# A change to a kernel

A Trainium2 kernel in raw Bass. Each change is traced through the code before it is run; then its result is given, and at the end why.

## The inputs

From the reference program:

~~~python
D_MODEL = 1024
BATCH = 1
SEQ = 256
DEPTH = 2
CTX_LEN = 256
GRID_W = 64
CONV_DIM = 512
CONV_K = 31
NA_HEADS = 8
HEAD_DIM = 64
NA_DIM = NA_HEADS * HEAD_DIM
NA_KH_MAX = 8
NA_KW = 16
ROPE_THETA = 10000.0
FFN_DIM = 2816
FFN_CONV_K = 3
N_BRANCH = 2
EPS = 1e-6
GLU_END = 2 * CONV_DIM
QKV_END = GLU_END + 3 * NA_DIM
IN_DIM = QKV_END + N_BRANCH * D_MODEL
N_META = 16
A_HEAD_DIM = 64
A_W = D_MODEL // 2
A_HEADS = A_W // A_HEAD_DIM
IDX_HEADS = 8
IDX_DIM = 64
TOPK_MAX = 256
B_HEAD_DIM = 64
B_HALF = B_HEAD_DIM // 2
B_W = D_MODEL // 4
B_HEADS = B_W // B_HEAD_DIM
C_HEAD_DIM = 64
C_W = D_MODEL // 4
C_HEADS = C_W // C_HEAD_DIM
RET_CHUNK = 128
ROPE_BASE = 10000.0
REL_BUCKETS = 32
REL_MAX_DIST = 128
D_FF = 4 * D_MODEL
Q_BLOCK = 128
IN_SIZES = (A_W, A_W, A_W, IDX_HEADS * IDX_DIM, IDX_DIM, IDX_HEADS, B_W, B_W, B_W, C_W, C_W, C_W, C_W)
IN_COLS = sum(IN_SIZES)
_first_inputs = second_inputs
_narrow_inputs = second_inputs
_drawn_inputs = setup_inputs
def setup_inputs(seed=0):
    out = dict(first_inputs(seed))
    for name, value in second_inputs(seed + 1).items():
        if name != "x":
            out[name + "_2"] = value
    return out
def setup_inputs(seed=0):
    import zlib
    import numpy as np
    out = dict(_drawn_inputs(seed))
    spreads = {}
    factors = {'na_rpb': 4.416, 'diff_lambda_2': 3.727}
    for name, (base, spread) in spreads.items():
        noise = np.random.default_rng([zlib.crc32(name.encode()), seed]).standard_normal(out[name].shape)
        drawn = base * np.exp(spread * noise) if base else spread * noise
        out[name] = jnp.asarray(drawn.astype(out[name].dtype))
    for name, factor in factors.items():
        out[name] = (out[name] * factor).astype(out[name].dtype)
    return out
~~~

## The kernel

This version passes the check below. Parts that the changes do not touch are left out, as marked.

~~~python
import math
from contextlib import ExitStack
import concourse.bass as bass
import numpy as np
from concourse import mybir
F32 = mybir.dt.float32
F32R = mybir.dt.float32r
ALU = mybir.AluOpType
ACT = mybir.ActivationFunctionType
AXX = mybir.AxisListType.X
P = 128
D = 1024
DC = D // P
SEQ = 256
CTX = 256
DEPTH = 2
# ... lines 17 to 19 left out
GRID_W = 64
CONV_C = 512 // P
# ... lines 22 to 24 left out
HD = 64
QC = HEADS * HD // P
FF_C = 2816 // P
RPB_PAD = 128
T_BOTH = SEQ + CTX
META = 16
T2 = SEQ + META
TOPK = 64
A_HEADS = 8
IDX_HEADS = 8
B_HEADS = 4
C_HEADS = 4
FF2_C = 4 * D // P
# ... lines 38 to 45 left out
ADA_RING = 8
# ... lines 47 to 68 left out
TAB = {}
# ... lines 70 to 74 left out
    TAB[_name] = (_n, _n + _w)
# ... lines 76 to 79 left out
def build(nc, A, out, marks):
# ... lines 81 to 83 left out
    seen = {}
    sems = {}
    counts = {}
    ctx = ExitStack()
    def sem(name):
        if name not in sems:
            sems[name] = ctx.enter_context(nc.semaphore(name))
            counts[name] = 0
        return sems[name]
    def done(name, key, by=1):
        s = sem(GROUP.get(name, name))
        counts[GROUP.get(name, name)] += by
        assert (name, key) not in seen, (name, key)
        seen[name, key] = counts[GROUP.get(name, name)]
        return s, by
    def again(name, n):
        counts[name] += n
    def after(name, key, plus=0):
        return sem(SAME.get(name, name)), marks.get((name, key), 1) + plus
    with ctx:
        top = [16512]
        def at(name, shape, dt, offset):
            t = nc.alloc_sbuf_tensor_at(name, [P, *shape], dt, offset=offset)
            return t[(slice(None),) * (len(shape) + 1)]
# ... lines 108 to 113 left out
        bank = [ctx.enter_context(nc.psum_tensor(f"bank{i}", [P, 512], F32)) for i in range(8)]
# ... lines 115 to 124 left out
        mod = sb("mod", [DEPTH, 6 * DC, 2])
        a1 = sb("a1", [DEPTH, DC, 2])
        a2 = sb("a2", [DEPTH, DC, 2])
# ... lines 128 to 134 stand in the diff
        top[0] += 12288
        rinv = at("rinv", [512], F32, work + 10240)
        p_x = at("p_x", [2, 512], F32, work)
        p_c = at("p_c", [2, 256], F32, work + 4096)
        pt_x = at("pt_x", [4, 256], F32, work + 6144)
        pt_c = at("pt_c", [2, 256], F32, work + 10240)
        up_a = at("up_a", [2, 512], F32, work)
# ... lines 142 to 149 stand in the diff
        pt1 = at("pt1", [2, 384], F32, work + 7360)
        relu2 = at("relu2", [2, N1 + N2], F32, work + 5184)
        x_at = top[0]
        X = sb("X", [DC, T_BOTH])
# ... lines 154 to 161 left out
        ffa = at("ffa", [FF_C, T_BOTH], F32, g_at)
# ... lines 163 to 167 left out
        V = sb("V", [4, 512])
# ... lines 169 to 180 left out
        u_hi = at("u_hi", [DC, T2], F32R, o)
        u_lo = at("u_lo", [DC, T2], F32R, o + DC * T2 * 4)
        H = at("H", [DC, T2], F32, o + 2 * DC * T2 * 4)
        decay0 = at("decay0", [4, T2], F32, o + 3 * DC * T2 * 4)
        assert 3 * DC * T2 * 4 + 4 * T2 * 4 <= 2 * DC * T_BOTH * 4
        tab2 = at("tab2", [2 * T2 + N1 + N2 + 4 * 384], F32, x_at)
        cos2, sin2, causal = tab2[:, 0:T2], tab2[:, T2:2 * T2], tab2[:, 2 * T2:2 * T2 + N1 + N2]
        decay1 = tab2[:, 2 * T2 + N1 + N2:].rearrange("p (h n) -> p h n", h=4)
# ... lines 189 to 195 left out
        ff2a = at("ff2a", [FF2_C, T2], F32, o)
# ... lines 197 to 203 left out
        wi_w = at("wi_w", [2, DC, 8], F32R, o)
        wi_r = at("wi_r", [DC, 8], F32, o + 512)
# ... lines 206 to 213 left out
        wis, lam = small[:, 32:48], small[:, 96:104]
# ... lines 215 to 218 left out
        by_offset = nc.dram_tensor("rpb_by_offset", (DEPTH, HEADS, 7, GRID_W, RPB_PAD), F32).ap()
        def par(layer, name, c=None, plus=0):
# ... lines 221 to 224 left out
        def par2(layer, name, c):
            return prm2[:, layer, PRM2[name][0] + c:PRM2[name][0] + c + 1]
        first = {}
        n = 0
        for kind, size in (("l1", L1_SLABS), ("l2", L2_SLABS)):
# ... lines 230 to 233 left out
        def streams(ap, layer, lo=0, hi=SEQ):
# ... lines 235 to 238 left out
        def parts(layer):
            return [(s, slice(s * SEQ, (s + 1) * SEQ)) for s in range(2 if layer == 0 else 1)]
        UNITS = [("a", h, 0) for h in range(A_HEADS)] + [("c", h, 0) for h in range(C_HEADS)]
        UNITS += [("b", h, c) for h in range(B_HEADS) for c in range(2)]
        N_UNITS = len(UNITS)
        def unit_steps(t, slab=None):
# ... lines 245 to 265 left out
        for st in L2_PLAN:
# ... lines 267 to 326 left out
            for q in range(reps * 8, N_SLABS):
                rest(q)
# ... lines 329 to 335 stand in the diff
                act.wait_ge(a, n + (0 if it is None else it * (8 // RING) * 16))
                if q >= RING:
                    act.wait_ge(sem("slab_used"), q - RING + 1 + (0 if it is None else it * 8))
                act.activation(w_hi[:, s, :], raw[:, s, :], ACT.Copy).then_inc(sem("w_hi_ready"), 1)
            def ahead(i):
                while nxt[0] <= min(i + RING - 1, N_SLABS - 1):
                    round_weights(nxt[0])
                    nxt[0] += 1
            def copy(dst, src, **kw):
                return act.activation(dst, src, ACT.Copy, **kw)
            tb = A["tables"]
# ... lines 347 to 356 left out
            for layer in range(DEPTH):
                for h in range(HEADS):
                    off = ((layer * HEADS + h) * 15 + 4) * RPB_PAD
                    src = bass.AP(A["rpb"].tensor, off, [[RPB_PAD, 7], [0, GRID_W], [1, RPB_PAD]])
# ... lines 361 to 368 left out
            def load_bias(layer, h):
                for t in range(2):
                    for r in range(2):
                        off = ((layer * HEADS + h) * 7 + 3 - (2 * t + r)) * GRID_W * RPB_PAD + GRID_W - 1
                        src = bass.AP(by_offset.tensor, off, [[RPB_PAD - 1, GRID_W], [GRID_W * RPB_PAD, 4], [1, GRID_W]])
                        act.dma_start(biash[r * GRID_W:(r + 1) * GRID_W, h % 2, t, :]
                                      .rearrange("p (a b) -> p a b", a=4), src)\
# ... lines 376 to 385 stand in the diff
                        act.wait_ge(*after("norm_summed" if summed else "norm_added", (tag, c - 2)))
                    dst = rinv[:, 0:T] if not summed and c == 0 else sq[:, c % 2, 0:T]
                    act.activation(dst, X_[:, c, 0:T], ACT.Square).then_inc(*done("norm_sq", (tag, c)))
                act.wait_ge(*after("norm_summed", (tag, DC - 1)))
                root(rinv[:, 0:T], aux[0][:, 0:T], "norm_root", tag)
            def norm_round(tag, hi, shift, streams_):
                for c in range(DC):
                    act.wait_ge(*after("normed", (tag, c)))
                    for st, cols in streams_:
# ... lines 395 to 398 left out
                        i.then_inc(*(done("norm_hi", (tag, c)) if st == streams_[-1][0] else done("norm_hi_part", (tag, c, st))))
            def network1(layer):
                T = n_tok(layer)
                first_slab = first["l1", layer]
                def shift(row):
                    return lambda c, st: mod[:, layer, row + c, st:st + 1]
# ... lines 405 to 411 stand in the diff
                ahead(first_slab)
                if layer == 0:
# ... lines 414 to 501 left out
                for c in range(CONV_C):
# ... lines 503 to 505 left out
                    copy(cv_hi[:, c, 0:T], sq[:, c % 2, 0:T]).then_inc(*done("conv_hi", (layer, c)))
                for m in range(DC):
                    ahead(s)
# ... lines 509 to 517 stand in the diff
                    for w, buf in enumerate((up_a, up_g)):
                        if it is None:
                            ahead(s + 2 * j + w)
                        else:
                            round_weights(nxt[0] + 2 * b + w, it)
                        act.wait_ge(sem("slab_used"), s + 2 * j + w + 1 + plus * 2)
                        if j >= 2 or it is not None:
                            act.wait_ge(sem("up_out"), base_up + j - 1 + plus)
                        cc = w * FF_C + j
                        wcol, bcol = par(layer, "fdw", 2 * FF_C + cc, plus), par(layer, "fdwb", cc, plus)
                        ps = lin[(2 * b + w) % 4]
                        act.activation(buf[:, b % 2, 0:T], ps[:, 0:T], ACT.Identity, bias=bcol, scale=wcol)\
                            .then_inc(*done("up_mid", (layer, j, w)))
                    act.wait_ge(sem("up_conv"), 2 * (base_up + j + 1) + plus * 2)
# ... lines 532 to 555 stand in the diff
                        act.dma_start(lamp[:, :], A["lam"][0:1, :].to_broadcast((P, P))).then_inc(*done("lam_in", 0, 16))
                        act.dma_start(decay0[0:16, :, :], tb[0:16, TAB["decay0"][0]:TAB["decay0"][1]]
                                      .rearrange("p (h n) -> p h n", h=4)).then_inc(*done("tab2_in", 0, 16))
                        nh = A_HEADS + B_HEADS
                        for r, (lo, n, off) in enumerate(((S1, N1, T2 - 1 - META), (S2, N2, T2 - 1 - META - P), (S0, N0, T2 - 1))):
                            act.dma_start(bias2[:, :, lo:lo + n],
                                          bass.AP(by_distance.tensor, off, [[VLEN - 1, P], [P * VLEN, nh], [1, n]]))\
# ... lines 563 to 572 stand in the diff
                    for b in range(8):
                        down(5 + b, b, it)
                nxt[0] = dn_first + 16
                again("down_hi", 8)
                down(FF_C - 1, 0)
            def network2(layer):
# ... lines 579 to 603 stand in the diff
                        c = k
                        ahead(s + L2_AT[step])
                        act.wait_ge(*after("chunk", (layer, "p2", c)))
                        ps = lin[l2_bank(step)][:, 0:T2]
                        if c >= GC:
                            act.activation(nt[:, c % 2, 0:T2], ps, ACT.Tanh, scale=0.5).then_inc(*done("p2_out", (layer, c)))
# ... lines 610 to 660 left out
                for c in range(4):
# ... lines 662 to 670 stand in the diff
                    if it is None:
                        ahead(s + j)
                    else:
                        round_weights(nxt[0] + b, it)
                    act.wait_ge(sem("slab_used"), s + j + 1 + plus)
                    if it is not None or j >= 2:
# ... lines 677 to 684 stand in the diff
                        ff1(8 + b, b, it)
# ... lines 686 to 704 stand in the diff
                with act.Fori(0, reps) as it:
                    for b in range(8):
                        ff2(7 + b, b, it)
                nxt[0] = f2 + reps * 8
                again("ff2_hi", 8 * (reps - 1))
                for j in range(7 + reps * 8, FF2_C):
                    ff2(j, j)
            for layer in range(DEPTH):
# ... lines 713 to 719 stand in the diff
            def claim(b):
                if b in readers:
                    pe.wait_ge(*after(*readers.pop(b)))
            def weights(i, it=None):
                pe.wait_ge(sem("w_lo_ready"), i + 1 + (0 if it is None else it * 8))
# ... lines 725 to 730 left out
            def chunk(i, b, T, a_hi, a_lo, key, reader, h_key=None):
                weights(i)
                claim(b)
                for k in range(DC):
                    if h_key:
                        pe.wait_ge(*after("norm_lo", (h_key, k)))
                    mm = three(bank[b][:, 0:T], i, k, a_hi[:, k, 0:T], a_lo[:, k, 0:T], k == 0, k == DC - 1)
# ... lines 738 to 740 left out
            def norm_sum(tag, T, summed=True):
                claim(4)
                if not summed:
                    pe.wait_ge(*after("norm_added", (tag, DC - 1)))
                    pe.matmul(aux[0][:, 0:T], ones_d, rinv[:, 0:T], start=True, stop=True)\
                        .then_inc(*done("norm_summed", (tag, DC - 1)))
                for c in range(DC if summed else 0):
                    pe.wait_ge(*after("norm_sq", (tag, c)))
                    pe.matmul(aux[0][:, 0:T], ones_d, sq[:, c % 2, 0:T], start=c == 0, stop=c == DC - 1)\
                        .then_inc(*done("norm_summed", (tag, c)))
                readers[4] = ("norm_root", tag)
            def ada_turn(u):
                pe.wait_ge(*after("ada_part_out", u))
                for j in range(4):
                    mm = pe.matmul(aux[2 + u % 2][:, 2 * j:2 * j + 2], ada_part[:, u % 2, j * P:(j + 1) * P], sel,
# ... lines 756 to 758 left out
            def ada(u):
                claim(6 + u % 2)
                for q in range(4):
                    a = 4 * u + q
                    pe.wait_ge(*ada_landed(a))
                    for j in range(2):
                        k = 2 * q + j
                        g = 32 * (k % 4)
                        mm = pe.matmul(aux[2 + u % 2][g:g + 32, :], cs[:, k, :], ada_raw[:, a % ADA_RING, j * 512:(j + 1) * 512],
                                       start=k < 4, stop=k >= 4, tile_position=(0, g))
                    mm.then_inc(*done("ada_slab_read", a))
                if u and u != ADA_FIRST:
                    ada_turn(u - 1)
                if u == ADA_FIRST - 1:
# ... lines 773 to 779 stand in the diff
                def ada_here(i):
# ... lines 781 to 862 left out
                def up(j, b, it=None):
                    plus = 0 if it is None else it * 4
                    for w in range(2):
                        i = s + 2 * j + w
                        weights(i, it)
                        bk = (2 * b + w) % 4
                        if it is None:
                            claim(bk)
                        else:
                            pe.wait_ge(sem("up_conv"), 2 * (FF_C * layer + j - 2) + w + 1 + plus * 2)
                        for k in range(DC):
                            if j == 0 and w == 0:
                                pe.wait_ge(*after("norm_lo", ((layer, 2), k)))
                            mm = three(bank[bk][:, 0:T], i, k, h_hi[:, k, 0:T], h_lo[:, k, 0:T], k == 0, k == DC - 1)
                        mm.then_inc(*done("slab_used", i))
                for j in range(2):
                    up(j, j)
                with pe.Fori(0, 5) as it:
                    for b in range(4):
# ... lines 882 to 905 stand in the diff
            def rope(layer, c):
                claim(5)
                src = qT[:, c, 0:SEQ] if c < QC else kT[:, c - QC, 0:SEQ]
                pe.wait_ge(*after("qk_out", (layer, c)))
                pe.matmul(aux[1][:, 0:SEQ], perm1, src, start=True, stop=True).then_inc(*done("rope_turn", (layer, c)))
# ... lines 911 to 925 left out
            def turn(layer, h):
# ... lines 927 to 932 left out
                if layer == 0:
                    pe.wait_ge(*after("attn_prob", (layer, h, 3)))
                    for t in range(2):
                        for k in range(2):
                            mm = pe.transpose(aux[2][:, (2 * t + k) * P:(2 * t + k + 1) * P],
# ... lines 938 to 940 left out
            def values(layer, h):
# ... lines 942 to 945 left out
                for k in range(4):
                    mm = pe.matmul(aux[3][r, 0:SEQ], V[:, k, h * HD:(h + 1) * HD], pt_x[:, k, :],
                                   start=k == 0, stop=k == 3)
                if layer == 0:
                    for k in range(2):
                        mm = pe.matmul(aux[3][r, SEQ:T_BOTH], V[:, 2 + k, h * HD:(h + 1) * HD], pt_c[:, k, :],
                                       start=k == 0, stop=k == 1)
                mm.then_inc(*done("attn_pv", (layer, h)))
                readers[7] = ("attn_lo", (layer, h))
# ... lines 955 to 962 stand in the diff
                    if kind == "slab":
                        reader = ("p2_out", (layer, k)) if k < GC else ("gate2", (layer, k))
                        chunk(s + L2_AT[step], l2_bank(step), T2, u_hi, u_lo, (layer, "p2", k), reader,
# ... lines 966 to 1034 left out
                def ff1(j, b, it=None):
                    plus = 0 if it is None else it * 8
                    weights(s + j, it)
                    if it is None:
                        if j < 4:
                            claim(b % 4)
                        else:
                            pe.wait_ge(*after("ff1_out", (layer, j - 4)))
                    else:
                        pe.wait_ge(sem("ff1_out"), FF2_C * layer + j - 3 + plus)
                    for k in range(DC):
                        if j == 0:
                            pe.wait_ge(*after("norm_lo", ((layer, 4), k)))
                        mm = three(lin[b % 4][:, 0:T2], s + j, k, u_hi[:, k, :], u_lo[:, k, :], k == 0, k == DC - 1)
                    mm.then_inc(*done("slab_used", s + j))
                for j in range(8):
                    ff1(j, j)
                with pe.Fori(0, 3) as it:
                    for b in range(8):
# ... lines 1054 to 1076 stand in the diff
            def rope2(layer, c):
                claim(5)
# ... lines 1079 to 1133 left out
            for b, (lo, hi) in enumerate(((0, 512), (512, VLEN))):
                mm = pe.matmul(lin[b][0:12, 0:hi - lo], relb[0:32, :], oneh[0:32, 0, lo:hi], start=True, stop=True)
            mm.then_inc(*done("vec_made", 0))
            readers[0] = readers[1] = ("vec_ready", 0)
            pe.wait_ge(*after("const_in", 1))
            pe.wait_ge(*after("c_silu", 0))
            for layer in range(DEPTH):
# ... lines 1141 to 1147 stand in the diff
                return dve.tensor_tensor(o, a, b, op)
            def ts(o, a, s1, op0, s2=None, op1=None):
# ... lines 1150 to 1158 left out
            def norm_add(tag, c, T):
                dve.wait_ge(*after("norm_sq", (tag, c)))
                if c > 1:
                    dve.wait_ge(*after("norm_added", (tag, c - 1)))
                tt(rinv[:, 0:T], rinv[:, 0:T], sq[:, c % 2, 0:T], ALU.add).then_inc(*done("norm_added", (tag, c)))
            def norm(tag, X_, T, hi, lo, scale, shift, streams_):
                inverse(rinv[:, 0:T], "norm_root", "norm_rinv", tag)
                def rest(c):
                    dve.wait_ge(*after("norm_hi", (tag, c)))
                    for st, cols in streams_:
                        h = hi[:, c, cols].bitcast(F32)
                        if shift is None:
                            i = tt(lo[:, c, cols], nb[:, c % 4, cols], h, ALU.subtract)
                        else:
                            i = stt(lo[:, c, cols], nb[:, c % 4, cols], shift(c, st), h, ALU.add, ALU.subtract)
                        i.then_inc(*(done("norm_lo", (tag, c)) if st == streams_[-1][0] else done("norm_lo_part", (tag, c))))
                for c in range(DC):
                    if c >= 4:
                        dve.wait_ge(*after("norm_lo", (tag, c - 4)))
                    for st, cols in streams_:
                        i = stt(nb[:, c % 4, cols], X_[:, c, cols], scale(c, st), rinv[:, cols], ALU.mult, ALU.mult)
                        i.then_inc(*(done("normed", (tag, c)) if st == streams_[-1][0] else done("normed_part", (tag, c))))
                    if c >= 2:
                        rest(c - 2)
                rest(DC - 2)
                rest(DC - 1)
# ... lines 1185 to 1217 left out
            def network1(layer):
# ... lines 1219 to 1359 left out
                def up(j, b, it=None):
                    plus = 0 if it is None else it * 4
                    for w, buf in enumerate((up_a, up_g)):
                        cc = w * FF_C + j
                        ps = streams(lin[(2 * b + w) % 4], layer)
                        acc = streams(buf[:, b % 2, :], layer)
                        dve.wait_ge(sem("up_mid"), 2 * (base + j) + w + 1 + plus * 2)
                        for t, (o, i) in ((0, (slice(1, SEQ), slice(0, SEQ - 1))), (2, (slice(0, SEQ - 1), slice(1, SEQ)))):
                            wcol = par(layer, "fdw", t * 2 * FF_C + cc, plus)
                            ins = stt(acc[:, :, o], ps[:, :, i], wcol, acc[:, :, o], ALU.mult, ALU.add)
                            if t == 0:
                                ins.then_inc(*done("up_left", (layer, j, w)))
                                dve.wait_ge(sem("up_left"), 2 * (base + j) + w + 1 + plus * 2)
                            else:
                                ins.then_inc(*done("up_conv", (layer, j, w)))
                    dve.wait_ge(sem("up_tanh"), base + j + 1 + plus)
                    t_ = up_t[:, b % 2, 0:T]
                    stt(t_, t_, 1.0, up_g[:, b % 2, 0:T], ALU.add, ALU.mult).then_inc(*done("up_silu", (layer, j)))
# ... lines 1378 to 1410 stand in the diff
                dve.wait_ge(*after("rope2_turn", (layer, c)))
                tt(nt[:, c % 2, 0:T2], aux[1][:, 0:T2], sin2, ALU.mult).then_inc(*done("rope2_part", (layer, c)))
                tt(src, src, cos2, ALU.mult).then_inc(*done("rope2_cos", (layer, c)))
                dve.wait_ge(*after("rope2_part", (layer, c)))
                dve.wait_ge(*after("rope2_cos", (layer, c)))
                tt(src, src, nt[:, c % 2, 0:T2], ALU.add).then_inc(*done("rope2_out", (layer, c)))
# ... lines 1417 to 1461 left out
            def network2(layer):
                if layer == 0:
                    inverse(rinv[:, 0:SEQ], "norm_root", "norm_rinv", ("fin", 1))
                    dve.wait_ge(*after("const2_in", 1))
                    for c in range(DC):
# ... lines 1467 to 1472 stand in the diff
                        dve.wait_ge(*after("lam_sum", (layer, 0)))
                    dve.tensor_tensor_reduce(small[:, 64:96], lamp[:, 64 * j:64 * j + 32], lamp[:, 64 * j + 32:64 * j + 64],
                                             1.0, 0.0, ALU.mult, ALU.add, lam[:, j:j + 1])\
                        .then_inc(*done("lam_sum", (layer, j)))
                lam_i = lambda_init(layer)
                dve.wait_ge(*after("lam_exp", layer))
                tt(lam[:, 4:5], lam[:, 3:4], lam[:, 2:3], ALU.subtract).then_inc(*done("lam_part", (layer, 2)))
                dve.wait_ge(*after("lam_part", (layer, 2)))
                ts(lam[:, 5:6], lam[:, 4:5], lam_i, ALU.subtract).then_inc(*done("lam_part", (layer, 3)))
                a = PRM2["dnorm"][0]
                ts(prm2[:, layer, a:a + 1], prm2[:, layer, a:a + 1], 1.0 - lam_i, ALU.mult).then_inc(*done("lam_part", (layer, 4)))
                a = PRM2["rnorm"][0]
# ... lines 1485 to 1494 stand in the diff
                        dve.wait_ge(*after("wi_made", layer))
                        ts(wis, aux[2][:, 0:16], IDX_HEADS ** -0.5 * 64 ** -0.5, ALU.mult).then_inc(*done("wi_out", layer))
                        if layer == 0:
                            dve.wait_ge(*after("tab2_in", 1))
                        dve.wait_ge(*after("wi_out", layer))
                    elif kind == "index":
                        h = k
                        dve.wait_ge(*after("index_relu", (layer, h)))
                        for t, (lo, n) in enumerate(((S1, N1), (S2, N2))):
                            w = wis[:, 8 * t + h:8 * t + h + 1]
                            src = relu2[:, h % 2, lo:lo + n]
# ... lines 1506 to 1536 left out
                        rope2(layer, QB - 1)
                    elif kind == "S":
# ... lines 1539 to 1545 stand in the diff
                        tt(o_lo[r, h // 2, :], aux[3][r, 0:T2], o_hi[r, h // 2, :].bitcast(F32), ALU.subtract)\
# ... lines 1547 to 1571 left out
                base = FF2_C * layer
                def ff1(j, b, it=None):
                    plus = 0 if it is None else it * 8
                    dve.wait_ge(sem("ff1_relu"), base + j + 1 + plus)
# ... lines 1576 to 1604 stand in the diff
                i.then_inc(*(done("vec_ready", 0) if b else done("vec_part", 0)))
# ... lines 1606 to 1705 left out
        at = {"qa": 0, "ka": 512, "va": 1024, "qi": 1536, "ki": 2048, "qb": 2120, "kb": 2376, "vb": 2632,
              "qc": 2888, "kc": 3144, "vc": 3400, "gc": 3656}
# ... lines 1708 to 1766 left out
    nc, again = emit(marks)
# ... lines 1768 to 1770 left out
~~~

## The check

Each version is built for the chip and then run in the instruction-level simulator with its race detector on. The run must end, and the outputs must be finite and agree with the reference within bounds. A version can fail by a data race, a semaphore race, a deadlock, NaN or inf, wrong values, a read of memory that it has not written, or a refusal by the build. The simulator fills memory that was never written with NaN and refuses most reads of bytes that still belong to an earlier tile. The race detector takes semaphore waits and drains, with what follows from them, as order. Queue order serves between TensorE's matmuls and transposes, except in the row-tile case below; on another engine it does not order a compute instruction's write after an earlier compute instruction's read, whatever the distance. It also counts as data races, when nothing orders them, two engines on one PSUM bank and 32-partition quadrant, reads included; two matmuls from different row tiles of one tiling mode into one bank and quadrant; and two Pool instructions in which different Q7 cores both read or both write the same 16 partitions, the cores being counted from each operand's start partition. A wait on an engine's compute instruction covers its earlier compute instructions. Most reads of SBUF or PSUM bytes last written under another tensor's name are refused, padding included.

## Change 1, to the kernel above

~~~diff
--- before.py
+++ after.py
@@ -128,7 +128,9 @@
         gh = sb("gh", [DEPTH, 2, DC, 2])
         small = sb("small", [128])
         eps = sb("eps", [8])
+        sq_at = top[0]
         sq = sb("sq", [2, 512])
+        nb_at = top[0]
         nb = sb("nb", [4, 512])
         nt, nr = nb[:, 0:2, :], nb[:, 2:4, :]
         work = top[0]
@@ -142,8 +144,8 @@
         up_g = at("up_g", [2, 512], F32, work + 4096)
         up_t = at("up_t", [2, 512], F32, work + 8192)
         glu_t = at("glu_t", [2, 512], F32, work)
-        dn_hi = at("dn_hi", [2, 512], F32R, work)
-        dn_lo = at("dn_lo", [2, 512], F32R, work + 4096)
+        dn_hi = at("dn_hi", [2, 512], F32R, sq_at)
+        dn_lo = at("dn_lo", [2, 512], F32R, nb_at)
         ada_part = at("ada_part", [2, 512], F32, work + 4096)
         p2 = at("p2", [3, S_ALL], F32, work)
         pt0 = at("pt0", [2, T2], F32, work + 5184)
@@ -329,7 +331,6 @@
         @block.scalar
         def _(act):
             nxt = [0]
-            summed_slab = [0]
             def round_weights(q, it=None):
                 i, s = q, q % RING
                 a, n = landed(i)
@@ -376,10 +377,10 @@
                             .then_inc(*done(f"bias_in{h % 2}", (layer, h, t, r), 16))
             def root(dst, mean, name, key):
                 act.activation(dst, mean, ACT.Sqrt, bias=eps[:, 0:1]).then_inc(*done(name, key))
-            def norm(tag, X_, T, k_ready, summed=True):
+            def norm(tag, X_, T, k_ready, summed=True, slab=None):
                 for c in range(DC):
-                    if not summed:
-                        ahead(summed_slab[0] + c)
+                    if slab is not None:
+                        ahead(slab + c)
                     if k_ready:
                         act.wait_ge(*after(*k_ready(c)))
                     if c >= (2 if summed else 3):
@@ -405,7 +406,7 @@
                 if layer == 0:
                     act.wait_ge(*after("x_in", 0))
                     act.wait_ge(*after("eps_set", 0))
-                norm((layer, 1), X, T_BOTH, None if layer == 0 else lambda c: ("down_out", (layer - 1, c)))
+                norm((layer, 1), X, T_BOTH, None if layer == 0 else lambda c: ("down_out", (layer - 1, c)), layer == 0)
                 if layer == 0:
                     for u in range(ADA_FIRST):
                         ada_copy(u)
@@ -509,9 +510,8 @@
                     act.wait_ge(*after("merged", (layer, m)))
                     copy(y_hi[:, m, 0:T], nr[:, m % 2, 0:T]).then_inc(*done("merge_hi", (layer, m)))
                     s += 1
-                summed_slab[0] = s
                 s += DC
-                norm((layer, 2), X, T, lambda c: ("mix_out", (layer, c)), summed=False)
+                norm((layer, 2), X, T, lambda c: ("mix_out", (layer, c)), False, s - DC)
                 norm_round((layer, 2), h_hi, shift(3 * DC), parts(layer))
                 def up(j, b, it=None):
                     plus = 0 if it is None else it * 4
@@ -532,24 +532,17 @@
                     act.activation(up_t[:, b % 2, 0:T], up_g[:, b % 2, 0:T], ACT.Tanh)\
                         .then_inc(*done("up_tanh", (layer, j)))
                 base_up = FF_C * layer
-                for j in range(2):
-                    up(j, j)
-                up_first = nxt[0]
-                with act.Fori(0, 5) as it:
-                    for b in range(4):
-                        up(2 + b, b, it)
-                nxt[0] = up_first + 40
-                again("up_mid", 4 * 2 * 4)
-                again("up_tanh", 4 * 4)
-                s += 2 * FF_C
+                s_down = s + 2 * FF_C
                 def down(j, b, it=None):
                     plus = 0 if it is None else it * 8
                     if it is not None or j >= 2:
-                        act.wait_ge(sem("slab_used"), s + j - 1 + plus)
+                        act.wait_ge(sem("slab_used"), s_down + j - 1 + plus)
                     src = ffa[:, j, 0:T] if it is None else ffa[:, bass.ds(j + plus, 1), 0:T].rearrange("p a t -> p (a t)")
-                    if j == 0:
+                    if j < 2:
+                        act.wait_ge(*after("up_out", (layer, j)))
+                    if j == 2:
                         act.wait_ge(*after("up_all", layer))
-                    if j == 1 and layer == DEPTH - 1:
+                    if j == 2 and layer == DEPTH - 1:
                         act.wait_ge(*after("vec_out", 0))
                         act.dma_start(H[:, :, 0:META], A["meta"]).then_inc(*done("meta_in", 0, 16))
                         act.dma_start(wi_r[:, :, :], A["wi"][0]).then_inc(*done("wi_in", 0, 16))
@@ -563,10 +556,25 @@
                                 .then_inc(*done("bias2_in", r, 16))
                     copy(dn_hi[:, j % 2, 0:T], src).then_inc(*done("down_hi", (layer, j)))
                     if it is None:
-                        ahead(s + j)
+                        if j >= 2:
+                            ahead(s_down + j)
                     else:
                         round_weights(nxt[0] + b, it)
-                for j in range(5):
+                for j in range(2):
+                    up(j, j)
+                for j in range(2):
+                    down(j, j)
+                up_first = nxt[0]
+                with act.Fori(0, 5) as it:
+                    for b in range(4):
+                        up(2 + b, b, it)
+                nxt[0] = up_first + 40
+                again("up_mid", 4 * 2 * 4)
+                again("up_tanh", 4 * 4)
+                s += 2 * FF_C
+                ahead(s)
+                ahead(s + 1)
+                for j in range(2, 5):
                     down(j, j)
                 dn_first = nxt[0]
                 with act.Fori(0, 2) as it:
@@ -579,25 +587,22 @@
                 s = first["l2", layer]
                 tag = ("n2", layer)
                 if layer == 0:
-                    norm(("fin", 1), X, SEQ, lambda c: ("down_out", (1, c)))
-                    for c in range(DC):
-                        act.wait_ge(*after("fin1", c))
-                    act.dma_start(tab2[:, :], tb[:, TAB["cos2"][0]:TAB["decay1"][1]]).then_inc(*done("tab2_in", 1, 16))
+                    norm(("fin", 1), X, SEQ, lambda c: ("down_out", (1, c)), False)
                     act.wait_ge(*after("meta_in", 0))
-                    act.wait_ge(*after("wi_in", 0))
                 else:
                     act.dma_start(lamp[:, :], A["lam"][layer:layer + 1, :].to_broadcast((P, P)))\
                         .then_inc(*done("lam_in", layer, 16))
-                    act.wait_ge(*after("ff2_out", (0, DC - 1)))
                     act.dma_start(wi_r[:, :, :], A["wi"][layer]).then_inc(*done("wi_in", layer, 16))
-                    act.wait_ge(*after("wi_in", layer))
-                act.wait_ge(*after("lam_sum", (layer, 1)))
-                act.activation(lam[:, 2:4], lam[:, 0:2], ACT.Exp).then_inc(*done("lam_exp", layer))
-                copy(wi_w[:, 0, :, :], wi_r[:, :, :]).then_inc(*done("wi_hi", layer))
-                norm((layer, 3), H, T2, None if layer == 0 else lambda c: ("ff2_out", (0, c)))
+                norm((layer, 3), H, T2, lambda c: ("fin1", c) if layer == 0 else ("ff2_out", (0, c)), layer == 0)
+                if layer == 0:
+                    act.dma_start(tab2[:, :], tb[:, TAB["cos2"][0]:TAB["decay1"][1]]).then_inc(*done("tab2_in", 1, 16))
                 ahead(s)
                 both = [(0, slice(0, T2))]
                 norm_round((layer, 3), u_hi, None, both)
+                act.wait_ge(*after("wi_in", layer))
+                copy(wi_w[:, 0, :, :], wi_r[:, :, :]).then_inc(*done("wi_hi", layer))
+                act.wait_ge(*after("lam_sum", (layer, 1)))
+                act.activation(lam[:, 2:4], lam[:, 0:2], ACT.Exp).then_inc(*done("lam_exp", layer))
                 for step in L2_PLAN:
                     kind, k = step[0:2]
                     if kind == "slab":
@@ -662,9 +667,8 @@
                     act.wait_ge(*after("bc_normed", (layer, c)))
                     copy(o_hi[:, 4 + c, :], nr[:, c % 2, 0:T2]).then_inc(*done("bc_hi", (layer, c)))
                 s += L2_FRONT + 8
-                summed_slab[0] = s
+                norm((layer, 4), H, T2, lambda c: ("mix2_out", (layer, c)), False, s)
                 s += DC
-                norm((layer, 4), H, T2, lambda c: ("mix2_out", (layer, c)), summed=False)
                 norm_round((layer, 4), u_hi, None, both)
                 def ff1(j, b, it=None):
                     plus = 0 if it is None else it * 8
@@ -677,8 +681,26 @@
                         act.wait_ge(sem("ff1_out"), base + j - 1 + plus)
                     act.activation(up_t[:, b % 2, 0:T2], lin[b % 4][:, 0:T2], ACT.Relu).then_inc(*done("ff1_relu", (layer, j)))
                 base = FF2_C * layer
+                s_ff2 = s + FF2_C
+                def ff2(j, b, it=None):
+                    plus = 0 if it is None else it * 8
+                    if it is not None or j >= 2:
+                        act.wait_ge(sem("slab_used"), s_ff2 + j - 1 + plus)
+                    src = ff2a[:, j, :] if it is None else ff2a[:, bass.ds(j + plus, 1), :].rearrange("p a t -> p (a t)")
+                    if j < 2:
+                        act.wait_ge(*after("ff1_out", (layer, j)))
+                    if j == 2:
+                        act.wait_ge(*after("ff1_all", layer))
+                    copy(dn_hi[:, j % 2, 0:T2], src).then_inc(*done("ff2_hi", (layer, j)))
+                    if it is None:
+                        if j >= 2:
+                            ahead(s_ff2 + j)
+                    else:
+                        round_weights(nxt[0] + b, it)
                 for j in range(8):
                     ff1(j, j)
+                for j in range(2):
+                    ff2(j, j)
                 f1 = nxt[0]
                 with act.Fori(0, 3) as it:
                     for b in range(8):
@@ -686,19 +708,9 @@
                 nxt[0] = f1 + 24
                 again("ff1_relu", 16)
                 s += FF2_C
-                def ff2(j, b, it=None):
-                    plus = 0 if it is None else it * 8
-                    if it is not None or j >= 2:
-                        act.wait_ge(sem("slab_used"), s + j - 1 + plus)
-                    src = ff2a[:, j, :] if it is None else ff2a[:, bass.ds(j + plus, 1), :].rearrange("p a t -> p (a t)")
-                    if j == 0:
-                        act.wait_ge(*after("ff1_all", layer))
-                    copy(dn_hi[:, j % 2, 0:T2], src).then_inc(*done("ff2_hi", (layer, j)))
-                    if it is None:
-                        ahead(s + j)
-                    else:
-                        round_weights(nxt[0] + b, it)
-                for j in range(7):
+                ahead(s)
+                ahead(s + 1)
+                for j in range(2, 7):
                     ff2(j, j)
                 reps = 3 if layer == 0 else 2
                 f2 = nxt[0]
@@ -713,7 +725,7 @@
                 network1(layer)
             for layer in range(DEPTH):
                 network2(layer)
-            norm(("fin", 2), H, T2, lambda c: ("ff2_out", (1, c)))
+            norm(("fin", 2), H, T2, lambda c: ("ff2_out", (1, c)), False)
         @block.tensor
         def _(pe):
             readers = {}
@@ -773,7 +785,7 @@
                     ada_turn(u)
             def network1(layer):
                 T = n_tok(layer)
-                norm_sum((layer, 1), T_BOTH)
+                norm_sum((layer, 1), T_BOTH, summed=layer == 0)
                 if layer == 0:
                     for u in range(ADA_BUBBLE):
                         ada(u)
@@ -882,24 +894,30 @@
                         up(2 + b, b, it)
                 again("slab_used", 4 * 8)
                 s += 2 * FF_C
-                pe.wait_ge(*after("up_all", layer))
-                def down(j, b, it=None):
+                def down(j, ms, it=None):
                     plus = 0 if it is None else it * 8
                     weights(s + j, it)
                     pe.wait_ge(sem("down_lo"), FF_C * layer + j + 1 + plus)
-                    for m in range(DC):
+                    for m in ms:
                         if j == 0:
                             claim(m)
                         mm = three(bank[m][:, 0:T], s + j, m, dn_hi[:, j % 2, 0:T], dn_lo[:, j % 2, 0:T],
                                    j == 0, j == FF_C - 1)
-                    mm.then_inc(*done("slab_used", s + j))
-                for j in range(5):
-                    down(j, j)
+                        if j == FF_C - 1 and m < DC - 1:
+                            mm.then_inc(*done("down_sum", (layer, m)))
+                    return mm
+                down(0, range(4, DC))
+                down(1, range(4, DC))
+                pe.wait_ge(*after("up_all", layer))
+                down(0, range(4)).then_inc(*done("slab_used", s))
+                down(1, range(4)).then_inc(*done("slab_used", s + 1))
+                for j in range(2, 5):
+                    down(j, range(DC)).then_inc(*done("slab_used", s + j))
                 with pe.Fori(0, 2) as it:
                     for b in range(8):
-                        down(5 + b, b, it)
+                        down(5 + b, range(DC), it).then_inc(*done("slab_used", s + 5 + b))
                 again("slab_used", 8)
-                down(FF_C - 1, 0)
+                down(FF_C - 1, range(DC)).then_inc(*done("slab_used", s + FF_C - 1))
                 seen["chunk", (layer, "down")] = counts["slab_used"]
                 for m in range(DC):
                     readers[m] = ("down_out", (layer, m))
@@ -955,8 +973,8 @@
             def network2(layer):
                 s = first["l2", layer]
                 if layer == 0:
-                    norm_sum(("fin", 1), SEQ)
-                norm_sum((layer, 3), T2)
+                    norm_sum(("fin", 1), SEQ, summed=False)
+                norm_sum((layer, 3), T2, summed=layer == 0)
                 fresh = True
                 for step in L2_PLAN:
                     kind, k = step[0:2]
@@ -1054,23 +1072,29 @@
                         ff1(8 + b, b, it)
                 again("slab_used", 16)
                 s += FF2_C
-                pe.wait_ge(*after("ff1_all", layer))
-                def ff2(j, b, it=None):
+                def ff2(j, ms, it=None):
                     plus = 0 if it is None else it * 8
                     weights(s + j, it)
                     pe.wait_ge(sem("ff2_lo"), FF2_C * layer + j + 1 + plus)
-                    for m in range(DC):
+                    for m in ms:
                         if j == 0:
                             claim(m)
                         mm = three(bank[m][:, 0:T2], s + j, m, dn_hi[:, j % 2, 0:T2], dn_lo[:, j % 2, 0:T2], j == 0, j == FF2_C - 1)
-                    mm.then_inc(*done("slab_used", s + j))
-                for j in range(7):
-                    ff2(j, j)
+                        if j == FF2_C - 1 and m < DC - 1:
+                            mm.then_inc(*done("ff2_sum", (layer, m)))
+                    return mm
+                ff2(0, range(4, DC))
+                ff2(1, range(4, DC))
+                pe.wait_ge(*after("ff1_all", layer))
+                ff2(0, range(4)).then_inc(*done("slab_used", s))
+                ff2(1, range(4)).then_inc(*done("slab_used", s + 1))
+                for j in range(2, 7):
+                    ff2(j, range(DC)).then_inc(*done("slab_used", s + j))
                 with pe.Fori(0, 3) as it:
                     for b in range(8):
-                        ff2(7 + b, b, it)
+                        ff2(7 + b, range(DC), it).then_inc(*done("slab_used", s + 7 + b))
                 again("slab_used", 16)
-                ff2(FF2_C - 1, 0)
+                ff2(FF2_C - 1, range(DC)).then_inc(*done("slab_used", s + FF2_C - 1))
                 seen["chunk", (layer, "ff2")] = counts["slab_used"]
                 for m in range(DC):
                     readers[m] = ("ff2_out", (layer, m))
@@ -1141,7 +1165,7 @@
                 network1(layer)
             for layer in range(DEPTH):
                 network2(layer)
-            norm_sum(("fin", 2), T2)
+            norm_sum(("fin", 2), T2, summed=False)
         @block.vector
         def _(dve):
             def tt(o, a, b, op):
@@ -1378,33 +1402,40 @@
                     dve.wait_ge(sem("up_silu"), base + j + 1 + plus)
                     dst = ffa[:, j, 0:T] if it is None else ffa[:, bass.ds(j + plus, 1), 0:T].rearrange("p a t -> p (a t)")
                     tt(dst, t_, up_a[:, b % 2, 0:T], ALU.mult).then_inc(*done("up_out", (layer, j)))
+                def down(j, b, it=None):
+                    plus = 0 if it is None else it * 8
+                    dve.wait_ge(sem("down_hi"), base + j + 1 + plus)
+                    src = ffa[:, j, 0:T] if it is None else ffa[:, bass.ds(j + plus, 1), 0:T].rearrange("p a t -> p (a t)")
+                    tt(dn_lo[:, j % 2, 0:T], src, dn_hi[:, j % 2, 0:T].bitcast(F32), ALU.subtract)\
+                        .then_inc(*done("down_lo", (layer, j)))
                 for j in range(2):
                     up(j, j)
+                for j in range(2):
+                    down(j, j)
                 with dve.Fori(0, 5) as it:
                     for b in range(4):
                         up(2 + b, b, it)
                 for n, k in (("up_left", 32), ("up_conv", 32), ("up_silu", 16), ("up_out", 16)):
                     again(n, k)
                 seen["up_all", layer] = counts["up_out"]
-                def down(j, b, it=None):
-                    plus = 0 if it is None else it * 8
-                    dve.wait_ge(sem("down_hi"), base + j + 1 + plus)
-                    src = ffa[:, j, 0:T] if it is None else ffa[:, bass.ds(j + plus, 1), 0:T].rearrange("p a t -> p (a t)")
-                    tt(dn_lo[:, j % 2, 0:T], src, dn_hi[:, j % 2, 0:T].bitcast(F32), ALU.subtract)\
-                        .then_inc(*done("down_lo", (layer, j)))
-                for j in range(5):
+                for j in range(2, 5):
                     down(j, j)
                 with dve.Fori(0, 2) as it:
                     for b in range(8):
                         down(5 + b, b, it)
                 again("down_lo", 8)
                 down(FF_C - 1, 0)
-                dve.wait_ge(*after("chunk", (layer, "down")))
+                ps = parts(layer)
+                tag = (layer + 1, 1) if layer + 1 < DEPTH else ("fin", 1)
+                n_norm = T_BOTH if layer + 1 < DEPTH else SEQ
                 for m in range(DC):
-                    ps = parts(layer)
+                    dve.wait_ge(*(after("down_sum", (layer, m)) if m < DC - 1 else after("chunk", (layer, "down"))))
                     for st, cols in ps:
                         i = stt(X[:, m, cols], bank[m][:, cols], gh[:, layer, 1, m, st:st + 1], X[:, m, cols], ALU.mult, ALU.add)
                         i.then_inc(*(done("down_out", (layer, m)) if st == ps[-1][0] else done("down_part", (layer, m))))
+                    if m >= 2:
+                        norm_add(tag, m - 1, n_norm)
+                norm_add(tag, DC - 1, n_norm)
                 seen["down_done", layer] = seen["down_out", (layer, DC - 1)]
             def rope2(layer, c):
                 src = pj[:, c, :]
@@ -1467,6 +1498,10 @@
                         stt(H[:, c, META:T2], X[:, c, 0:SEQ], fin_g[:, 0, c:c + 1], rinv[:, 0:SEQ], ALU.mult, ALU.mult)\
                             .then_inc(*done("fin1", c))
                     dve.wait_ge(*after("meta_in", 0))
+                def gain(name):
+                    return lambda c, st: par2(layer, name, c)
+                both = [(0, slice(0, T2))]
+                norm((layer, 3), H, T2, u_hi, u_lo, gain("nmix"), None, both)
                 dve.wait_ge(*after("lam_in", layer))
                 for j in range(2):
                     if j:
@@ -1485,10 +1520,6 @@
                 ts(prm2[:, layer, a:a + 2], prm2[:, layer, a:a + 2], 0.5, ALU.mult).then_inc(*done("lam_part", (layer, 5)))
                 dve.wait_ge(*after("wi_hi", layer))
                 tt(wi_w[:, 1, :, :], wi_r[:, :, :], wi_w[:, 0, :, :].bitcast(F32), ALU.subtract).then_inc(*done("wi_lo", layer))
-                def gain(name):
-                    return lambda c, st: par2(layer, name, c)
-                both = [(0, slice(0, T2))]
-                norm((layer, 3), H, T2, u_hi, u_lo, gain("nmix"), None, both)
                 for step in L2_PLAN:
                     kind, k = step[0:2]
                     if kind == "wi":
@@ -1539,7 +1570,8 @@
                         biased_max(layer, k)
                     elif kind == "T":
                         probabilities(layer, k)
-                    elif kind == "V" and UNITS[k][0] == "a":
+                    if (kind == "T" and k and UNITS[k - 1][0] == "a"):
+                        k = k - 1
                         h = UNITS[k][1]
                         r = slice((h % 2) * HD, (h % 2) * HD + HD)
                         dve.wait_ge(*after("unit_out", (layer, k)))
@@ -1576,29 +1608,35 @@
                     dst = ff2a[:, j, :] if it is None else ff2a[:, bass.ds(j + plus, 1), :].rearrange("p a t -> p (a t)")
                     t_ = up_t[:, b % 2, 0:T2]
                     tt(dst, t_, t_, ALU.mult).then_inc(*done("ff1_out", (layer, j)))
-                for j in range(8):
-                    ff1(j, j)
-                with dve.Fori(0, 3) as it:
-                    for b in range(8):
-                        ff1(8 + b, b, it)
-                again("ff1_out", 16)
-                seen["ff1_all", layer] = counts["ff1_out"]
                 def ff2(j, b, it=None):
                     plus = 0 if it is None else it * 8
                     dve.wait_ge(sem("ff2_hi"), base + j + 1 + plus)
                     src = ff2a[:, j, :] if it is None else ff2a[:, bass.ds(j + plus, 1), :].rearrange("p a t -> p (a t)")
                     tt(dn_lo[:, j % 2, 0:T2], src, dn_hi[:, j % 2, 0:T2].bitcast(F32), ALU.subtract)\
                         .then_inc(*done("ff2_lo", (layer, j)))
-                for j in range(7):
+                for j in range(8):
+                    ff1(j, j)
+                for j in range(2):
+                    ff2(j, j)
+                with dve.Fori(0, 3) as it:
+                    for b in range(8):
+                        ff1(8 + b, b, it)
+                again("ff1_out", 16)
+                seen["ff1_all", layer] = counts["ff1_out"]
+                for j in range(2, 7):
                     ff2(j, j)
                 with dve.Fori(0, 3) as it:
                     for b in range(8):
                         ff2(7 + b, b, it)
                 again("ff2_lo", 16)
                 ff2(FF2_C - 1, 0)
-                dve.wait_ge(*after("chunk", (layer, "ff2")))
+                tag = (layer + 1, 3) if layer + 1 < DEPTH else ("fin", 2)
                 for m in range(DC):
+                    dve.wait_ge(*(after("ff2_sum", (layer, m)) if m < DC - 1 else after("chunk", (layer, "ff2"))))
                     tt(H[:, m, :], bank[m][:, 0:T2], H[:, m, :], ALU.add).then_inc(*done("ff2_out", (layer, m)))
+                    if m >= 2:
+                        norm_add(tag, m - 1, T2)
+                norm_add(tag, DC - 1, T2)
             dve.wait_ge(*after("vec_made", 0))
             for b, (lo, hi) in enumerate(((0, 512), (512, VLEN))):
                 i = tt(vec[0:12, lo:hi], lin[b][0:12, 0:hi - lo], oneh[0:12, 1, lo:hi], ALU.add)
~~~

### Trace

1. The hunks in order.
- Allocation: `sq_at` and `nb_at` recorded; `dn_hi` moves from `work` to `sq_at`, `dn_lo` from `work + 4096` to `nb_at`.
- ACT norm: parameter `slab` replaces `summed_slab`; norms (1,1), ("fin",1), (1,3) and ("fin",2) become unsummed.
- ACT network1: norm (layer,2) passes `s - DC`; `down(0)` and `down(1)` run before the up loop; `up_all` waited at j == 2; `ahead(s)`, `ahead(s + 1)` after the loop.
- ACT network2: `wi`, `lam` and `tab2` work reordered around norm (layer,3); `ff2(0)`, `ff2(1)` moved before the ff1 loop.
- PE: matching `norm_sum` flags; `down` and `ff2` take a range of banks; banks 4..7 start early; new `down_sum` and `ff2_sum` on the last slab.
- DVE: `down` and `ff2` split the same way; final adds wait per bank; `norm_add` interleaved; norm (layer,3) earlier; the "a" head output moves to the next "T" step.

2. Addresses. `sq` is `[2, 512]` fp32: slot 0 is bytes 0..2047 from `sq_at`, slot 1 is 2048..4095. `dn_hi` is `[2, 512]` F32R at `sq_at`, with the same slots. `dn_lo` covers 4096 bytes from `nb_at`, which are `nb[:, 0:2]`, also `nt`. Lines of `sb` are left out; `at` takes the recorded offset, as `x_at` does for `X`. No size grows.

3. Does early `dn_hi` collide with norm (layer,2)? ACT wrote `sq` there for c = 1..7 and DVE read it in `norm_add`. PE waits `norm_added` for DC-1 before `norm_summed`, and ACT waits `norm_summed` before `root`. The later ACT copy into `dn_hi` is thus behind every read of `sq`, which closes it.

4. Does early `dn_lo` collide with `nb`? The last users of `nb` slots 0 and 1 are c = 4 and 5. ACT reads them in `norm_round`, and DVE waits `norm_hi`. DVE reads them in `rest(4)` and `rest(5)` with increments of `norm_lo`; PE waits `norm_lo` for k = 0..7 in `up(0)`, ACT follows through `slab_used`, and DVE follows through `up_mid`. The DVE write of `dn_lo` comes after that chain.

5. Could the early banks deadlock? PE's `down(0, range(4, DC))` comes after its up loop and needs `down_lo` base + 1, which needs `down_hi` of j = 0, which needs `up_out` of j = 0. ACT and DVE both issue these before their loops, so neither needs PE's later work. ACT's `ahead(s + 1)` asks at most for `slab_used` of s + 1, the use of slab s. PE gives it after `down(1, range(4, DC))`, whose slab s + 1 needs only an earlier `round_weights`, in ACT's up loop; it gives slab s first after `up_all`. `up_all` comes from DVE and needs no further rounding. No cycle appears. Banks 0..3 wait for `up_all`, so the DVE readers of `lin` are finished before overwriting.

6. The last slab of the down product, layer 0. FF_C = 2816 // 128 = 22, so j = 21, and `j % 2` = 1: PE reads `dn_hi[:, 1, 0:512]` and `dn_lo[:, 1, 0:512]` for m = 0 through 7. After each m below 7 it increments:
`mm.then_inc(*done("down_sum", (layer, m)))`.
`slab_used` for this slab comes only with m = 7.

7. DVE on the other side: for m = 0 it waits `down_sum` (0,0), updates `X[:, 0]` and signals `down_out` (0,0). For m = 1 it waits `down_sum` (0,1) and signals `down_out` (0,1). At that point PE's m = 2..7 products on slab 21 have no ordering with DVE's signal.

8. ACT afterwards: `down(FF_C - 1, 0)` is its last step in network1(0), then network1(1) calls norm (1,1) with `layer == 0` false, so `summed=False`. The loop's first trips:
- c = 0: waits `down_out` (0,0), writes `rinv`. That is at `work + 10240`, no longer near any `dn` buffer.
- c = 1: waits `down_out` (0,1); `c >= 3` is false, so no second wait; `slab` is None, so no `ahead`. The destination is `sq[:, 1, 0:512]`.
- c = 2: waits `down_out` (0,2), writes `sq[:, 0]`, which slab 20 used.
So c = 1 writes bytes 2048..4095 from `sq_at`, exactly `dn_hi[:, 1]`, which PE reads for m = 2..7.

9. Does something earlier on ACT cover slab 21? Its `down(21)` waits `slab_used` at `s_down + j - 1`, i.e. slabs up to `s_down + 19` used. The `ahead(s_down + 21)` call can round up to q = i + RING - 1, and `round_weights` then waits `slab_used` of q - RING + 1 = i, which is slabs through i - 1, that is slab 20. The increment for slab 21 would be i + 1. So neither covers it. `ahead(first_slab)` stands after norm (1,1), too late.

10. Could PE's order help? A wait on `down_sum` (0,1) covers m = 0 and 1 and earlier matmuls; it says nothing of later ones. Matmuls complete in program order according to the Trainium skill's TensorE page, which makes m = 2..7 later than the signal, not earlier. ACT's write and PE's read are on different engines with only this semaphore chain between them, so the write after read is unordered. In the former code DVE waited for `chunk` (layer,"down"), after m = 7, before the first `down_out`, and `dn_hi` lay in `work`; both protections are gone.

11. The same pattern elsewhere: norm ("fin",1) after layer 1 uses T = 256, c = 1 on `sq[:, 1]`, against slab 21 again. For ff2, FF2_C = 32 and j = 31 has slot 1; norm (1,3) and ("fin",2) wait `ff2_out` (…,1), fed by `ff2_sum` (…,1), and write `sq[:, 1]` likewise. `nb` is safer: DVE writes it only after `norm_root`, behind `norm_summed`, which PE issues after all the products.

12. Other moves. The DVE `norm_add` calls wait `norm_sq` and give `norm_added`; ACT at c = 3 waits `norm_added` 1, issued by DVE at m = 2, so no cycle. The "T" step hunk drains head k - 1 one step later; the intervening PE lines are left out, and no fault can be read from what is printed.

13. Weighing: the fault at step 8 is a structural missing order between ACT's Square into `sq[:, 1]` and PE's reads of `dn_hi[:, 1]`, first met at the end of network1(0). A detector that follows waits should report it on any schedule, ahead of any numeric comparison. The forecast is a data race.

Verdict before the run: it fails with a data race (chance of passing: 4 in 100).

### Result

The version read memory that it had not written, or went out of bounds.

~~~text
RuntimeError: Attempt to read data for sbuf tensor dn_hi_75 (id: 32) accessed memory that's potentially conflicting with
  - sq_64 (line 106, 
~~~

## Trying a fix

Step 8 found it: PE's read of `dn_hi` (`dn_hi_75`, id 32) meets bytes that ACT's Square rewrote as `sq` (`sq_64`, line 106; the message is cut there). `nb` slots 2 and 3 keep the early start; the move also cures the ff2 cases of step 11.

~~~diff
--- before.py
+++ after.py
@@ -129,5 +129,4 @@
         small = sb("small", [128])
         eps = sb("eps", [8])
-        sq_at = top[0]
         sq = sb("sq", [2, 512])
         nb_at = top[0]
@@ -145,5 +144,5 @@
         up_t = at("up_t", [2, 512], F32, work + 8192)
         glu_t = at("glu_t", [2, 512], F32, work)
-        dn_hi = at("dn_hi", [2, 512], F32R, sq_at)
+        dn_hi = at("dn_hi", [2, 512], F32R, nb_at + 4096)
         dn_lo = at("dn_lo", [2, 512], F32R, nb_at)
         ada_part = at("ada_part", [2, 512], F32, work + 4096)
~~~

`dn_hi` now takes the upper 4096 bytes of `nb`, beside `dn_lo`, and no space is added. Its first writes wait for `up_out` or `ff1_out`, behind `norm_lo` of c = 6 and 7. The next norm writes `nb` only after `norm_root`, behind every product. A left-out use of `nr` during the products, or a fault in the reordered `wi` loads or "T" steps, could still show. A pass is the likelier outcome. Chance of passing: 79 in 100.

The patched version passed the check.

The pass confirms that `nb` slots 2 and 3 are free for `dn_hi`, so the patch cures the fault; the patched version was not run on a chip. It adds no wait and keeps the early slabs and the per-bank signals. The hunks for `wi`, `lam` and "T" passed together with the rest, and no run tested one alone.

## Why change 1 failed

The deciding rule is the check's own: most reads of SBUF or PSUM bytes last written under another tensor's name are refused. Before the change `dn_hi` lay at `work`, apart from `sq`, and DVE waited for `chunk` before its first final add, so either one kept the Square away from PE's last products. The message, as cut, names the two tensors but neither the engine nor the instruction; that PE's products and ACT's Square are the pair follows from steps 7 to 10.

A chip could be harmed (not run): the Trainium skill's architecture overview calls unsynchronised access to the same memory a real hazard, and if ACT's write lands before PE's last reads, the overwritten values feed the remaining sums.

The trace in hindsight. The wrong place is step 13: "A detector that follows waits should report it on any schedule, ahead of any numeric comparison". It ranked the race report only against a comparison of values and left out the check's other test, which refuses most reads of bytes "last written under another tensor's name".

The printed allocation already showed two names on one range, and the printed order showed why the write can land first: ACT needs only m = 0 and 1, while PE still has six m values of `three(...)` to read. A write between those reads makes the next one a read of foreign bytes.

Step 11's remark that `nb` is safer is sound, and the patched version stands on it. Step 4 traced only slots 0 and 1, but its chain waits for `norm_lo` up to k = 7 and so covers slots 2 and 3 as well.

To carry over. When a scratch buffer is aliased onto another name and its last consumer begins to signal per bank, check that the next writer of the old name waits for the last read, not the first signal. If it does not, weigh a refused read under a foreign name beside a race report.
